# A change to a kernel

A Trainium2 kernel in Tile. Each change is traced through the code before it is run; then its result is given, and at the end why.

## The inputs

From the reference program:

~~~python
D_MODEL = 1024
BATCH = 1
SEQ = 512
DEPTH = 2
N_MIXERS = 4
EXPAND = 2
D_INNER = EXPAND * D_MODEL
EPS = 1e-6
SSD_HEAD_DIM = 64
SSD_HEADS = D_INNER // SSD_HEAD_DIM
SSD_GROUPS = 8
SSD_HPG = SSD_HEADS // SSD_GROUPS
SSD_STATE = 128
SSD_CONV = 5
SSD_CHUNK = 128
SSD_CONV_DIM = D_INNER + 2 * SSD_GROUPS * SSD_STATE
SSD_PROJ = D_INNER + SSD_CONV_DIM + 2 * SSD_HEADS
GLA_HEADS = 4
GLA_DK = D_MODEL // 2 // GLA_HEADS
GLA_DV = D_INNER // GLA_HEADS
GLA_RANK = 16
GLA_NORMALIZER = 16.0
GLA_CHUNK = 64
GLA_QK = GLA_HEADS * GLA_DK
GLA_PROJ = 2 * GLA_QK + 2 * D_INNER + 2 * GLA_RANK
HY_ORDER = 2
HY_SHORT = 3
HY_EMB = 33
HY_BANDS = (HY_EMB - 1) // 2
HY_FFN = 64
HY_INNER = 2
HY_FAST_PCT = 0.3
HY_SLOW_PCT = 1.5
HY_TARGET = 1e-2
HY_PROJ = (HY_ORDER + 2) * D_INNER
HY_FILT = 2 * HY_ORDER * D_INNER
ML_HEADS = 4
ML_DH = D_INNER // ML_HEADS
ML_DK = ML_DH // 2
ML_CONV = 5
ML_CHUNK = 64
ML_PROJ = 3 * D_INNER + 4 * ML_HEADS
DEPTH_2 = 1
CONV_CH = D_MODEL // 2
def setup_inputs(seed=0):
    out = dict(first_inputs(seed))
    for name, value in second_inputs(seed + 1).items():
        if name != "x":
            out[name + "_2"] = value
    return out
def setup_inputs(seed=0):
    import zlib
    import numpy as np
    out = dict(_drawn_inputs(seed))
    spreads = {}
    factors = {'ssd_d': 5.594,
     'ssd_gnorm': 3.005,
     'gla_norm': 3.199,
     'gla_b_gate': 8.0,
     'gla_onorm': 6.421,
     'norm_mix_g_2': 6.617,
     'conv_b_2': 4.364,
     'conv_ln_g_2': 7.59,
     'conv_ln_b_2': 8.0,
     'q_norm_g_2': 8.0,
     'kv_norm_g_2': 8.0,
     'norm_xattn_g_2': 8.0,
     'norm_mem_g_2': 8.0,
     'norm_mlp_g_2': 10.12,
     'final_norm_g_2': 7.969}
    for name, (base, spread) in spreads.items():
        noise = np.random.default_rng([zlib.crc32(name.encode()), seed]).standard_normal(out[name].shape)
        drawn = base * np.exp(spread * noise) if base else spread * noise
        out[name] = jnp.asarray(drawn.astype(out[name].dtype))
    for name, factor in factors.items():
        out[name] = (out[name] * factor).astype(out[name].dtype)
    return out
~~~

## The kernel

This version passes the check below. Parts that the changes do not touch are left out, as marked.

~~~python
import math
import numpy as np
from contextlib import ExitStack, contextmanager
from itertools import chain
import concourse.bass as bass
import concourse.tile as tile
from concourse import mybir
from concourse.masks import make_identity
from concourse._compat import with_exitstack
F32 = mybir.dt.float32
F32R = mybir.dt.float32r
I32 = mybir.dt.int32
# ... lines 13 to 15 left out
PSUM = bass.MemoryType.PSUM
DRAM = bass.MemoryType.DRAM
P = 128
S = 512
NT = 4
D = 1024
KD = 8
# ... lines 23 to 27 left out
class Cols:
    def __init__(self, kb, items):
        self.kb = kb
        self.at = {}
# ... lines 32 to 37 left out
        self.todo = [[] for _ in range(nt)]
# ... lines 39 to 46 left out
    def load(self):
        nc, kb = self.kb.nc, self.kb
# ... lines 49 to 53 left out
        for t, parts in enumerate(self.todo):
            used = max(o + m for o, m, _ in parts)
            ps = kb.psc.tile([P, P], F32, tag="sa", name="colps")
            nc.tensor.transpose(ps[:, :used], raw[:used, t, :], kb.ident[:used, :used])
            nc.scalar.copy(self.cols[:, t * P : t * P + used], ps[:, :used])
# ... lines 59 to 64 left out
    def tile(self, shape, dtype, tag, name):
        return self.pool.tile(shape, dtype, tag=tag, name=name, bufs=self.banks[tag])
class KB:
    def __init__(self, ctx, tc, I, out):
        self.tc, self.nc, self.I, self.out = tc, tc.nc, I, out
# ... lines 70 to 72 left out
        self.wraw = pool("wraw", 2)
        self.wsp = pool("wsp", WSP)
        self.act = pool("act", 1)
        self.pmm = pool("pmm", PMM, space=PSUM)
        self.dram = pool("dram", 1, space=DRAM)
        self.ident = self.const.tile([P, P], F32, name="ident")
        make_identity(nc, self.ident)
# ... lines 80 to 86 left out
    def small_banks(self, ctx, name, **banks):
        self.psc = PsumTags(ctx.enter_context(self.tc.tile_pool(name=name, bufs=1, space=PSUM)), **banks)
    def by_hand(self):
        return self.tc.manual_schedule(engines={self.nc.tensor.engine})
    def early(self):
        return self.tc.high_priority(offset=EARLY)
# ... lines 93 to 104 left out
    def split(self, v):
        nc = self.nc
        k, n = v.shape[1], v.shape[2]
        hi = self.wsp.tile([P, 1024], F32R, tag="wh", name="whi")[:, : k * n].rearrange("p (k n) -> p k n", n=n)
        lo = self.wsp.tile([P, 1024], F32R, tag="wl", name="wlo")[:, : k * n].rearrange("p (k n) -> p k n", n=n)
        with self.early():
            nc.scalar.copy(hi, v)
# ... lines 112 to 118 left out
    def drain(self, steps):
        for _ in steps:
            pass
    def chan(self, *a, **k):
        self.drain(self.chan_steps(*a, **k))
    def chan_steps(self, W, c0, m, emit, xh=None, xl=None, k=KD):
        xh = self.uh if xh is None else xh
        xl = self.ul if xl is None else xl
        n = xh.shape[2]
        per = 2048 // (k * P)
        for i0 in range(0, m, per):
            g = min(per, m - i0)
            raw = self.load_w(W[:, c0 + i0 * P : c0 + (i0 + g) * P], k)
            step = max(1, 1024 // (k * P))
            for j0 in range(0, g, step):
                gg = min(step, g - j0)
                hi, lo = self.split(raw[:, :, j0 * P : (j0 + gg) * P])
                for j in range(gg):
                    ps = self.pmm.tile([P, S], F32, tag="mm", name="mmps")
                    for kk in range(k):
                        self.mm3(ps[:, :n], hi[:, kk, j * P : (j + 1) * P], lo[:, kk, j * P : (j + 1) * P],
                                 xh[:, kk, :], xl[:, kk, :], kk == 0, kk == k - 1)
                        if kk == k - 1:
                            emit(i0 + j0 + j, ps[:, :n])
                        yield
    def tok(self, *a, **k):
        self.drain(self.tok_steps(*a, **k))
    def tok_steps(self, W, c0, emit, xh=None, xl=None, k=KD, width=256):
        xh = self.uh if xh is None else xh
        xl = self.ul if xl is None else xl
        nt = xh.shape[2] // P
        raw = self.load_w(W[:, c0 : c0 + width], k)
        q = max(1, 1024 // width)
        parts = []
        for k0 in range(0, k, q):
            parts.append(self.split(raw[:, k0 : min(k, k0 + q), :]))
        for t in range(nt):
            ps = self.pmm.tile([P, S], F32, tag="mm", name="mmps")
            for kk in range(k):
                hi, lo = parts[kk // q]
                self.mm3(ps[:, :width], xh[:, kk, t * P : (t + 1) * P], xl[:, kk, t * P : (t + 1) * P],
                         hi[:, kk % q, :], lo[:, kk % q, :], kk == 0, kk == k - 1)
                if kk == k - 1:
                    emit(t, ps[:, :width])
                yield
    def hilo(self, hi, lo, src, scale):
        nc = self.nc
        nc.scalar.activation(hi, src, AF.Copy, scale=scale) if not isinstance(scale, float) or scale != 1.0 else nc.scalar.copy(hi, src)
# ... lines 167 to 171 left out
    def sums(self, acc):
        nc = self.nc
        n = acc.shape[1] // P
        ps = self.psc.tile([P, NT, 2], F32, tag="sa", name="stps")
# ... lines 176 to 189 left out
    def row_bcast(self, rs, dst):
        nc = self.nc
        n = rs.shape[1]
        ps = self.psc.tile([P, S], F32, tag="sa", name="rbps")
        for j in range(n):
            nc.tensor.matmul(ps[:, j * P : (j + 1) * P], lhsT=rs[:, j : j + 1].to_broadcast([P, P]), rhs=self.ident,
                             start=True, stop=True)
        nc.scalar.copy(dst, ps[:, : n * P])
# ... lines 198 to 205 left out
    def norm(self, gname, name):
# ... lines 207 to 211 left out
        R = self.const.tile([P, S], F32, tag="R", name="R")
        self.row_bcast(rs, R)
        rh = self.const.tile([P, NT], F32, name=name + "h")
        self.nc.vector.tensor_scalar(out=rh, in0=rs, scalar1=0.5, scalar2=None, op0=ALU.mult)
        return rs, rh, R
    def load_x(self, x, gain, xtile):
# ... lines 218 to 221 left out
        row = [self.act.tile([1, S], F32, tag="nacc", name="xgain", bufs=2) for _ in range(2)]
# ... lines 223 to 228 left out
        for q in range(2):
            ps = self.psc.tile([P, S], F32, tag="sa", name="xgps")
            nc.tensor.matmul(ps, lhsT=self.ones[0:1, :], rhs=row[q], start=True, stop=True)
            g.append(ps)
        for t in range(NT):
            nc.scalar.activation(self.hT[:, 0:2, :], xt[t].rearrange("p (a b) -> p a b", b=S), AF.Square,
                                 accum_out=st[:, 0, t : t + 1])
# ... lines 236 to 238 left out
        for t in range(NT):
            ts = slice(t * P, (t + 1) * P)
            for q in range(2):
# ... lines 242 to 245 left out
                ps = self.psc.tile([P, 4, P], F32, tag="sb", name="xps")
                for k in range(4):
                    nc.tensor.transpose(ps[:, k, :], b[:, k * P : (k + 1) * P], self.ident)
                h, l = self.uh[:, 4 * q : 4 * q + 4, ts], self.ul[:, 4 * q : 4 * q + 4, ts]
                nc.scalar.copy(h, ps)
                nc.vector.tensor_tensor(out=l, in0=ps, in1=h.bitcast(F32), op=ALU.subtract)
        self.xt = xt
    def load_h(self):
        nc, xt = self.nc, self.xt
        for t in range(NT):
            for q in range(2):
                ps = self.psc.tile([P, 4, P], F32, tag="sb", name="xps")
                for k in range(4):
                    nc.tensor.transpose(ps[:, k, :], xt[t][:, (4 * q + k) * P : (4 * q + k + 1) * P], self.ident)
                nc.scalar.copy(self.hT[:, 4 * q : 4 * q + 4, t * P : (t + 1) * P], ps)
    def out_proj(self, *a, **k):
        self.drain(self.out_steps(*a, **k))
    def out_steps(self, W, r0, parts, m0=0, m1=KD, ahead=1):
        nc = self.nc
        ks = [(h, l, i) for h, l in parts for i in range(h.shape[1])]
        k = len(ks)
        per = 2048 // (k * P)
        per = min(per, m1 - m0)
        step = min(per, 1024 // (k * P))
        split, raw = {}, {}
        def weights(m):
            i0, j0 = (m - m0) // per, (m - m0) // step
            if i0 not in raw:
                c = m0 + i0 * per
                raw[i0] = self.load_w(W[r0 : r0 + k * P, c * P : (c + per) * P], k)
            if j0 not in split:
                o = (j0 * step - i0 * per) * P
                split[j0] = self.split(raw[i0][:, :, o : o + step * P])
            j = (m - m0) % step
            return (w[:, :, j * P : (j + 1) * P] for w in split[j0])
        groups = [range(m0, m0 + ahead)] + [range(m, m + 1) for m in range(m0 + ahead, m1)]
        for ms in groups:
            tiles = {}
            for kk, (yh, yl, i) in enumerate(ks):
                for m in ms:
                    hi, lo = weights(m)
                    if kk == 0:
                        tiles[m] = self.pmm.tile([P, S], F32, tag="mm", name="ops")
                    self.mm3(tiles[m], hi[:, kk, :], lo[:, kk, :], yh[:, i, :], yl[:, i, :], kk == 0, kk == k - 1)
                    if kk == k - 1:
                        nc.vector.tensor_tensor(out=self.hT[:, m, :], in0=tiles[m], in1=self.hT[:, m, :], op=ALU.add)
                    yield
def rope_tables(kb, tmp):
    nc, I = kb.nc, kb.I
# ... lines 295 to 324 left out
    kb.sin = kb.const.tile(shp, F32, name="rsin")
    kb.cos = kb.const.tile(shp, F32, name="rcos")
# ... lines 327 to 332 left out
class SSD:
    G = 8
    def __init__(self, kb):
        self.kb = kb
        self.nc = kb.nc
        I = kb.I
        self.W = I["ssd_w_in"][0]
        self.Wo = I["ssd_w_out"][0]
    def prepare(self, ctx):
        kb, nc, I = self.kb, self.nc, self.kb.I
        kb.small_banks(ctx, "ssdp", sa=2, sb=3)
# ... lines 344 to 350 left out
        kb, nc, c = self.kb, self.nc, self.p1
# ... lines 352 to 357 left out
        kb.gg = kb.const.tile([P, KD], F32, name="gg")
        nc.vector.tensor_tensor(out=kb.gg, in0=kb.cols.cols[:, a : a + KD], in1=kb.cols.cols[:, b : b + KD], op=ALU.mult)
    def steps(self):
        kb, nc, I = self.kb, self.nc, self.kb.I
# ... lines 362 to 369 left out
        for i, (sg, op) in enumerate(((1, ALU.is_ge), (-1, ALU.is_ge), (-1, ALU.is_gt), (1, ALU.is_gt))):
            nc.gpsimd.affine_select(out=tri[:, i, :], in_=tri[:, i, :], pattern=[[sg, P]], compare_op=op, fill=0.0,
# ... lines 372 to 375 left out
        ps = kb.pmm.tile([64, S], F32, tag="mm", name="dtps")
# ... lines 377 to 379 left out
        nc.scalar.copy(xc, ps)
        pt = kb.psc.tile([P, NT, 64], F32, tag="sb", name="dtt")
        for j in range(NT):
            nc.tensor.transpose(pt[:, j, :], xc[:, j * P : (j + 1) * P], kb.ident[:64, :64])
        wk = c.tile([P, 6, NT * 64], F32, tag="sa", name="stw")
# ... lines 385 to 387 left out
        nc.vector.tensor_tensor(out=r3(xd), in0=pt, in1=row(0), op=ALU.add)
        nc.scalar.activation(ta, xd, AF.Abs)
        nc.scalar.activation(ta, ta, AF.Exp, scale=-1.0)
        nc.scalar.activation(rows[:, 1, :], rows[:, 1, :], AF.Exp)
        nc.vector.tensor_scalar(out=tb, in0=ta, scalar1=2.0, scalar2=None, op0=ALU.add)
        nc.vector.reciprocal(tb, tb)
# ... lines 394 to 402 left out
        pc = kb.psc.tile([64, NT, P], F32, tag="sb", name="cumc")
# ... lines 404 to 408 left out
        nc.scalar.copy(cum, pc)
# ... lines 410 to 413 left out
        for i in range(2):
            ps = kb.psc.tile([P, NT, 64], F32, tag="sb", name="cumt")
# ... lines 416 to 418 left out
        pe = kb.psc.tile([P, NT, 64], F32, tag="sb", name="etps")
        nc.tensor.matmul(pe, lhsT=kb.ones, rhs=r3(la), start=True, stop=True)
        self.nlb, self.ec, self.wt, self.et = (c.tile([P, NT, 64], F32, name=nm) for nm in ("nlb", "ec", "wt", "etb"))
        nc.scalar.activation(self.ec, sums[0], AF.Exp)
        nc.scalar.activation(self.wt, sums[1], AF.Exp)
        nc.scalar.activation(self.et, pe, AF.Exp)
# ... lines 425 to 428 left out
    def conv(self, ct, ps, acc):
        kb, nc = self.kb, self.nc
# ... lines 431 to 434 left out
        nc.scalar.copy(xp[:, 2 : S + 2], ps)
        nc.scalar.activation(acc, xp[:, 2 : S + 2], AF.Identity, scale=w(2), bias=self.cw[:, 160 + ct : 161 + ct])
# ... lines 437 to 441 left out
    def project_xbc(self, g):
        kb, nc = self.kb, self.nc
# ... lines 444 to 450 left out
        kb.chan(self.W, 2048 + 2048 + 128 * g, 1, xbc("B", 16 + g))
        kb.chan(self.W, 2048 + 3072 + 128 * g, 1, xbc("C", 24 + g))
        kb.chan(self.W, 2048 + 256 * g, 2, xbc("x", 2 * g))
        return dict(g=g, B=outs["B", 0], C=outs["C", 0], x=[outs["x", 0], outs["x", 1]])
    def transposes(self, st):
        kb, nc = self.kb, self.nc
        xt = st["xt"] = self.p2.tile([P, NT, 256], F32, tag="xtok", name="xtok")
        bt = st["bt"] = self.p2.tile([P, NT, P], F32, tag="btok", name="btok", bufs=1)
        for src, dst in ((st["B"], bt), (st["x"][0], xt[:, :, 0:P]), (st["x"][1], xt[:, :, P:])):
            ps = kb.psc.tile([P, NT, P], F32, tag="sa", name="xtp")
            for t in range(NT):
                nc.tensor.transpose(ps[:, t, :], src[:, t * P : (t + 1) * P], kb.ident)
            nc.scalar.copy(dst, ps)
    def project_z(self, st):
        kb, nc = self.kb, self.nc
# ... lines 466 to 470 left out
        kb.tok(self.W, 256 * st["g"], z)
    def decays(self, st):
        kb, nc = self.kb, self.nc
        h0 = 4 * st["g"]
        st["m"] = []
        for h in range(4):
            es = []
            for d in range(2):
# ... lines 479 to 482 left out
                nc.gpsimd.affine_select(out=e, in_=e, pattern=[[0, NT], [sg, P]], compare_op=ALU.is_ge, fill=-BIG,
                                        base=0, channel_multiplier=-sg)
                for c in range(NT):
                    nc.scalar.activation(e[:, c, :], e[:, c, :], AF.Exp, bias=self.nlb[:, c, row : row + 1])
# ... lines 487 to 489 left out
    def scan_a(self, st):
        kb, nc = self.kb, self.nc
# ... lines 492 to 494 left out
        cb = kb.psc.tile([P, NT, P], F32, tag="sa", name="cbps")
# ... lines 496 to 498 left out
        nc.scalar.copy(cbs, cb)
        sa = st["sa"] = self.p1.tile([P, NT, S], F32, tag="sa", name="sa")
        def delta(c, d0, d1):
# ... lines 502 to 506 left out
            ps = kb.psc.tile([P, 2, 256], F32, tag="sa", name="dsps")
# ... lines 508 to 513 left out
        L = lambda c: sa[:, c, 0:256]
        Rr = lambda c: sa[:, c, 256:512]
        d0 = delta(0, 0, 1)
        nc.scalar.copy(L(1), d0[:, 0, :])
        d3 = delta(3, 1, 2)
        nc.scalar.copy(Rr(2), d3[:, 1, :])
# ... lines 520 to 527 left out
    def scan_b(self, st):
        kb, nc = self.kb, self.nc
        g, xt, C, sa, zs, ms = (st[k] for k in ("g", "xt", "C", "sa", "zs", "m"))
# ... lines 531 to 536 left out
        for c in range(NT):
# ... lines 538 to 541 left out
            cs = kb.psc.tile([P, 2, 256], F32, tag="sa" if end else "sb", name="csps")
            nc.tensor.matmul(cs[:, d0:d1, :], lhsT=C[:, c * P : (c + 1) * P],
                             rhs=sa[:, c, :].rearrange("p (d n) -> p d n", d=2)[:, d0:d1, :], start=True, stop=True)
# ... lines 545 to 552 left out
            yp = kb.psc.tile([P, 256], F32, tag="sb", name="yps")
# ... lines 554 to 559 left out
            nc.scalar.activation(ti[:, 0, :], y, AF.Square, accum_out=ss[:, c : c + 1])
        st["ss"] = ss
    def scan_c(self, st):
        kb, nc = self.kb, self.nc
# ... lines 564 to 571 left out
        for i in range(2):
            ps = kb.psc.tile([P, S], F32, tag="sb", name="ytp")
            for c in range(NT):
                nc.tensor.transpose(ps[:, c * P : (c + 1) * P], yg[:, c, i * P : (i + 1) * P], kb.ident)
            kb.hilo(yh[:, i, :], yl[:, i, :], ps, kb.cols("ssd_gnorm", 2 * g + i))
        return yh, yl
    def run(self):
        kb = self.kb
        with ExitStack() as ctx:
# ... lines 581 to 583 left out
            def out(g0, n, m0=0, m1=KD):
                kb.out_proj(self.Wo, g0 * 256, [ys[g] for g in range(g0, g0 + n)], m0, m1)
# ... lines 586 to 604 left out
class GLA:
    def __init__(self, kb):
        self.kb = kb
# ... lines 608 to 610 left out
    def prepare(self, ctx):
        kb, nc, I = self.kb, self.nc, self.kb.I
        kb.small_banks(ctx, "glap", sa=2, sb=3)
# ... lines 614 to 622 left out
        nc.vector.tensor_scalar(out=self.w2, in0=kb.ident, scalar1=1.0, scalar2=None, op0=ALU.add)
        self.low = c.tile([P, P], F32, name="low")
        nc.gpsimd.memset(self.low, 1.0)
        nc.gpsimd.affine_select(out=self.low, in_=self.low, pattern=[[-1, P]], compare_op=ALU.is_gt, fill=0.0,
                                base=0, channel_multiplier=1)
        self.rs, self.rh, self.R = kb.norm("gla_norm", "rs_gla")
# ... lines 629 to 633 left out
        ps = kb.pmm.tile([32, S], F32, tag="mm", name="glps")
# ... lines 635 to 638 left out
        nc.gpsimd.tensor_tensor(out=self.gl, in0=self.gl, in1=self.R[:32], op=ALU.mult)
    def gates(self, h):
        kb, nc = self.kb, self.nc
# ... lines 642 to 645 left out
        for d in range(2):
            b = kb.cols("gla_b_gate", 4 * d + h)
            ps = kb.psc.tile([P, S], F32, tag="sa", name="lgps")
            nc.tensor.matmul(ps, lhsT=self.wg[:, d, h * P : (h + 1) * P], rhs=self.gl, start=True, stop=True)
            nc.scalar.activation(e[:, d, :], ps, AF.Abs, bias=b)
            pss.append(ps)
        nc.scalar.activation(e, e, AF.Exp, scale=-1.0)
        nc.scalar.activation(e, e, AF.Ln, bias=1.0)
        for d in range(2):
# ... lines 655 to 673 left out
            nc.scalar.activation(w[:, o], w[:, o], AF.Exp, scale=1.0 / 16)
# ... lines 675 to 677 left out
    def project(self, h):
        kb, nc = self.kb, self.nc
        q = self.p1.tile([P, S], F32, tag="q", name="q")
        k = self.p1.tile([P, S], F32, tag="k", name="k")
        def ev(dst, sc):
            def f(i, ps):
                if h == 0:
                    nc.vector.tensor_scalar(out=dst, in0=ps, scalar1=sc, scalar2=None, op0=ALU.mult)
                    nc.gpsimd.tensor_tensor(out=dst, in0=dst, in1=self.R, op=ALU.mult)
                else:
                    nc.vector.scalar_tensor_tensor(out=dst, in0=ps, scalar=sc, in1=self.R, op0=ALU.mult, op1=ALU.mult)
            return f
        kb.chan(self.W, 128 * h, 1, ev(q, 128 ** -0.5))
        kb.chan(self.W, 512 + 128 * h, 1, ev(k, 1.0))
        cms, ws = self.gates(h)
        qg, kg = [], []
        for d in range(2):
            for src, sc, dst, nm in ((q, 1.0 / 16, qg, "qg"), (k, -1.0 / 16, kg, "kg")):
                t = self.p1.tile([P, S], F32, tag=f"{nm}{d}", name=nm)
                nc.scalar.activation(t, cms[d], AF.Exp, scale=sc)
# ... lines 698 to 700 left out
        def values(j):
            def vf(t, ps):
                nc.scalar.activation(v[:, t, 256 * j : 256 * (j + 1)], ps, AF.Copy, scale=self.rs[:, t : t + 1])
            kb.tok(self.W, 1024 + 512 * h + 256 * j, vf)
        kt = []
        for d in range(2):
            values(d)
            ps = kb.psc.tile([P, NT, P], F32, tag="sa", name="ktp")
            cs = range(0, 3) if d == 0 else range(1, 4)
            for c in cs:
                nc.tensor.transpose(ps[:, c, :], kg[d][:, c * P : (c + 1) * P], kb.ident)
            t = self.p1.tile([P, NT, P], F32, tag=f"kt{d}", name="kt")
            nc.scalar.copy(t[:, cs[0] : cs[-1] + 1, :], ps[:, cs[0] : cs[-1] + 1, :])
            kt.append(t)
        return dict(h=h, qg=qg, kg=kg, kt=kt, v=v, ws=ws)
    def project_z(self, st):
        kb, nc = self.kb, self.nc
        h = st["h"]
        zs = self.p1.tile([P, NT, S], F32, tag="zs", name="zs")
        for j in range(2):
# ... lines 721 to 725 left out
            kb.tok(self.W, 3072 + 512 * h + 256 * j, zf)
        st["zs"] = zs
    def scan_a(self, st):
        kb, nc = self.kb, self.nc
        h, qg, kg, kt, v, ws = (st[n] for n in ("h", "qg", "kg", "kt", "v", "ws"))
        aps = []
        for d in range(2):
            ps = kb.psc.tile([P, NT, P], F32, tag="sa", name="atp")
# ... lines 734 to 742 left out
        for i in range(3):
            for d in range(2):
                c, n = (i, i + 1) if d == 0 else (3 - i, 2 - i)
                ps = kb.psc.tile([P, S], F32, tag="sa", name="dsp")
# ... lines 747 to 756 left out
    def scan_b(self, st):
        kb, nc = self.kb, self.nc
        qg, v, zs, att, T = (st[n] for n in ("qg", "v", "zs", "att", "T"))
        yg = self.p1.tile([P, NT, S], F32, tag="yg", name="yg")
        for c in range(NT):
            cs = slice(c * P, (c + 1) * P)
            ps = kb.psc.tile([P, S], F32, tag="sb", name="op")
# ... lines 764 to 769 left out
            nc.scalar.activation(sq, ps, AF.Square, accum_out=ss[:, 0:1])
# ... lines 771 to 776 left out
    def scan_c(self, st):
        kb, nc, yg = self.kb, self.nc, st["yg"]
        outs = []
        for i2 in range(2):
            yh = self.p2.tile([P, 2, S], F32R, tag="yh", name="yh", bufs=2)
            yl = self.p2.tile([P, 2, S], F32R, tag="yl", name="yl", bufs=2)
            for i in range(2):
                ps = kb.psc.tile([P, S], F32, tag="sb", name="ytp")
                j = 2 * i2 + i
                for c in range(NT):
                    nc.tensor.transpose(ps[:, c * P : (c + 1) * P], yg[:, c, j * P : (j + 1) * P], kb.ident)
# ... lines 788 to 790 left out
    def run(self):
        kb = self.kb
        with ExitStack() as ctx:
            self.prepare(ctx)
            for h in range(4):
# ... lines 796 to 799 left out
                if h > 0:
                    kb.out_proj(self.Wo, (h - 1) * 512, parts, 0, cut)
                self.scan_b(st)
                if h == 3:
                    kb.out_proj(self.Wo, (h - 1) * 512, parts, cut, KD)
                parts = self.scan_c(st)
            kb.out_proj(self.Wo, 3 * 512, parts)
NEG = -3.0e38
NG0 = 6
NG1 = 8
class Stack:
    def __init__(self, tiles):
        self.tiles = tiles
# ... lines 813 to 816 left out
class Block:
    def __init__(self, kb):
        self.kb = kb
        self.nc = kb.nc
        self.W = kb.I["w_in_2"][0]
    def prepare(self, ctx):
        kb, nc, I = self.kb, self.nc, self.kb.I
        kb.small_banks(ctx, "blkp", sa=2, sb=2, so=1)
# ... lines 825 to 829 left out
        nc.gpsimd.affine_select(out=self.cb, in_=self.cb, pattern=[[-1, P]], compare_op=ALU.is_ge, fill=NEG,
                                base=0, channel_multiplier=1)
    def enter(self):
        kb, nc = self.kb, self.nc
        acc = [kb.act.tile([P, S], F32, tag="nacc", name="nacc", bufs=2) for _ in range(2)]
        for k in range(KD):
            kb.hilo(kb.uh[:, k, :], kb.ul[:, k, :], kb.hT[:, k, :], kb.gg[:, k : k + 1])
            kb.squares(kb.hT[:, k, :], acc[0], k == 0)
            kb.squares(kb.hT[:, k, :], acc[1], k == 0, kb.cols("final_norm", k))
        s1, s2 = kb.sums(acc[0]), kb.sums(acc[1])
        st = kb.const.tile([P, 4, NT], F32, name="enst")
        ms, r1, m2, r2 = (st[:, i, :] for i in range(4))
        nc.vector.tensor_scalar(out=ms, in0=s1, scalar1=1.0 / D, scalar2=EPS, op0=ALU.mult, op1=ALU.add)
        kb.power(r1, ms)
        nc.vector.tensor_tensor(out=m2, in0=r1, in1=r1, op=ALU.mult)
        nc.vector.tensor_tensor(out=m2, in0=s2, in1=m2, op=ALU.mult)
        nc.vector.tensor_scalar(out=m2, in0=m2, scalar1=1.0 / D, scalar2=EPS, op0=ALU.mult, op1=ALU.add)
        kb.power(r2, m2)
        nc.vector.tensor_tensor(out=r2, in0=r2, in1=r1, op=ALU.mult)
        self.R = kb.const.tile([P, S], F32, tag="R", name="R")
        kb.row_bcast(r2, self.R)
        R1 = kb.act.tile([P, S], F32, tag="nacc", name="R1", bufs=2)
        kb.row_bcast(r1, R1)
        with kb.later(400):
            for k in range(KD):
                nc.vector.scalar_tensor_tensor(out=kb.hT[:, k, :], in0=kb.hT[:, k, :], scalar=kb.cols("final_norm", k),
                                               in1=R1, op0=ALU.mult, op1=ALU.mult)
    def memory(self):
        kb, nc, I = self.kb, self.nc, self.kb.I
        ss = self.pb.tile([P, 4], F32, name="mss")
        self.mh = self.pb.tile([P, KD, 256], F32R, tag="ch", name="mh")
        self.ml = self.pb.tile([P, KD, 256], F32R, tag="cl", name="ml")
        self.xk = self.pb.tile([P, 4, 256], F32, name="xk")
        self.xv = self.pb.tile([P, 2, S], F32, name="xv")
        mt = kb.wraw.tile([P, 2, D], F32, tag="w", name="memt")
        nc.sync.dma_start(mt, I["mem_2"][0].rearrange("(t p) d -> p t d", p=P))
        for t in range(2):
            nc.scalar.activation(self.xv, mt[:, t, :].rearrange("p (k n) -> p k n", n=S), AF.Square, accum_out=ss[:, t : t + 1])
        nc.vector.tensor_scalar(out=ss[:, 0:2], in0=ss[:, 0:2], scalar1=1.0 / D, scalar2=EPS, op0=ALU.mult, op1=ALU.add)
        kb.power(ss[:, 2:4], ss[:, 0:2])
        for t in range(2):
            nc.vector.tensor_scalar(out=mt[:, t, :], in0=mt[:, t, :], scalar1=ss[:, 2 + t : 3 + t], scalar2=None, op0=ALU.mult)
        for k in range(KD):
            ps = kb.psc.tile([P, 256], F32, tag="sa", name="mtp")
            for t in range(2):
                nc.tensor.transpose(ps[:, t * P : (t + 1) * P], mt[:, t, k * P : (k + 1) * P], kb.ident)
            kb.hilo(self.mh[:, k, :], self.ml[:, k, :], ps, kb.cols("norm_mem", k))
# ... lines 877 to 887 stand in the diff
        def fa(i, ps):
            nc.gpsimd.memset(z[:, 0:30], 0.0)
            nc.vector.tensor_tensor(out=z[:, 30:], in0=ps, in1=self.R, op=ALU.mult)
        def fg(i, ps):
            if j < 1:
                g = self.pa.tile([P, S], F32, tag="PT", name="cg", bufs=2)
            elif j < 3:
                g = kb.act.tile([P, S], F32, tag="nacc", name="cg", bufs=2)
            else:
                g = self.pb.tile([P, S], F32, tag="cg", name="cg")
            nc.vector.tensor_tensor(out=g, in0=ps, in1=self.R, op=ALU.mult)
            nc.scalar.activation(g, g, AF.Tanh, scale=0.5)
            nc.vector.scalar_tensor_tensor(out=z[:, 30:], in0=g, scalar=1.0, in1=z[:, 30:], op0=ALU.add, op1=ALU.mult)
            self.conv_tile(j, z)
        yield from kb.chan_steps(W, 128 * j, 1, fa)
        yield from kb.chan_steps(W, 512 + 128 * j, 1, fg)
    def project(self):
        kb, nc, I, W = self.kb, self.nc, self.kb.I, self.W
        self.cq = self.pa.tile([P, 3, S], F32, tag="kt", name="cq")
        self.ckv = self.pa.tile([P, 2, S], F32, tag="vt", name="ckv")
        def lat(dst):
            return lambda i, ps: nc.vector.tensor_tensor(out=dst[:, i, :], in0=ps, in1=self.R, op=ALU.mult)
        kb.chan(W, 1024, 3, lat(self.cq))
        kb.chan(W, 1408, 2, lat(self.ckv))
        raw = kb.wraw.tile([P, KD, 32], F32, tag="w", name="krraw")
        nc.sync.dma_start(raw, W[:, 1664:1696].rearrange("(k p) n -> p k n", p=P))
        hi, lo = kb.split(raw)
        ps = kb.pmm.tile([32, S], F32, tag="mm", name="krps")
        for k in range(KD):
            kb.mm3(ps, hi[:, k, :], lo[:, k, :], kb.uh[:, k, :], kb.ul[:, k, :], k == 0, k == KD - 1)
        self.kr = self.pa.tile([32, S], F32, tag="PT", name="kr", bufs=2)
        nc.vector.tensor_tensor(out=self.kr, in0=ps, in1=self.R[:32], op=ALU.mult)
    def gates(self, i0, n):
        kb, nc = self.kb, self.nc
        def f(i, ps):
            if i0 + i < NG1:
                g = self.p1.tile([P, S], F32, tag="gt", name="gt", bufs=NG1)
            else:
                g = self.pb.tile([P, S], F32, tag="gt", name="gt", bufs=16 - NG1)
            nc.vector.tensor_tensor(out=g, in0=ps, in1=self.R, op=ALU.mult)
            nc.scalar.activation(g, g, AF.Tanh, scale=0.5)
            self.gt[i0 + i] = g
        return kb.chan_steps(self.W, 1696 + P * i0, n, f)
    def conv_tile(self, j, z):
        kb, nc = self.kb, self.nc
        if j == 0:
# ... lines 934 to 937 left out
        acc = self.ca[j] = (self.p1 if j < 3 else self.pb).tile([P, S], F32, name=f"cacc{j}")
        w = lambda i: self.cw[:, 4 * i + j : 4 * i + j + 1]
        nc.scalar.activation(acc, z[:, 30:], AF.Identity, scale=w(30), bias=kb.cols("conv_b_2", j))
# ... lines 941 to 943 left out
    def conv_norm(self):
        kb, nc = self.kb, self.nc
        sm = self.pb.tile([P, S], F32, tag="cg", name="csum")
# ... lines 947 to 949 left out
        ps = kb.psc.tile([P, S], F32, tag="sa", name="cmps")
        nc.tensor.matmul(ps, lhsT=kb.ones, rhs=sm, start=True, stop=True)
# ... lines 952 to 957 left out
        R = self.pb.tile([P, S], F32, tag="cg", name="Rln")
        kb.row_bcast(rs, R)
# ... lines 960 to 963 left out
        self.ch = self.pb.tile([P, 4, S], F32R, tag="ch", name="ch")
        self.cl = self.pb.tile([P, 4, S], F32R, tag="cl", name="cl")
        for j in range(4):
            c = self.ca[j]
            nc.vector.tensor_tensor(out=c, in0=c, in1=R, op=ALU.mult)
            th = self.pb.tile([P, S], F32, tag="zp", name="lnth", bufs=2)
            nc.scalar.activation(th, c, AF.Tanh, scale=gb[:, j : j + 1], bias=gb[:, 4 + j : 5 + j])
            nc.scalar.activation(c, c, AF.Identity, scale=gb[:, j : j + 1], bias=gb[:, 4 + j : 5 + j])
            nc.vector.scalar_tensor_tensor(out=c, in0=th, scalar=1.0, in1=c, op0=ALU.add, op1=ALU.mult)
            kb.hilo(self.ch[:, j, :], self.cl[:, j, :], c, 1.0)
    def latents(self):
        kb, nc, I = self.kb, self.nc, self.kb.I
# ... lines 976 to 982 left out
        h, l = (self.p1.tile([P, 3, S], F32R, tag=t, name="latq") for t in ("oh", "ol"))
# ... lines 984 to 987 left out
        for j in range(3):
            def f(t, ps, j=j):
                nc.scalar.activation(qf[:, t, 256 * j : 256 * (j + 1)], ps, AF.Copy, scale=rqs[:, t : t + 1])
            kb.tok(I["w_uq_2"][0], 256 * j, f, xh=h, xl=l, k=3)
        h, l = (Stack([self.p1.tile([P, S], F32R, tag="gt", name="latkv", bufs=NG1) for _ in range(2)]) for _ in range(2))
# ... lines 993 to 995 left out
        for j in range(4):
# ... lines 997 to 1000 left out
            kb.tok(I["w_ukv_2"][0], 256 * j, f, xh=h, xl=l, k=2)
        ps = kb.psc.tile([P, NT, 32], F32, tag="sa", name="krtp")
        for t in range(NT):
            nc.tensor.transpose(ps[:, t, :], self.kr[:, t * P : (t + 1) * P], kb.ident[:32, :32])
# ... lines 1005 to 1017 left out
        ps = kb.psc.tile([96, S], F32, tag="sa", name="krp")
        for t in range(NT):
            nc.tensor.matmul(ps[64:96, t * P : (t + 1) * P], lhsT=kro[:, t, :], rhs=kb.ident, start=True, stop=True)
        for i in range(2):
            nc.scalar.copy(self.kT[i][64:96, :], ps[64:96, :])
# ... lines 1023 to 1034 left out
    def softmax(self, ps, n, dst):
        nc = self.nc
        mx = self.p1.tile([P, 3], F32, tag="smx", name="smx", bufs=4)
        nc.vector.tensor_reduce(out=mx[:, 0:1], in_=ps, axis=mybir.AxisListType.X, op=ALU.max, negate=True)
        nc.scalar.activation(dst, ps, AF.Exp, bias=mx[:, 0:1], accum_out=mx[:, 1:2])
        nc.vector.reciprocal(mx[:, 2:3], mx[:, 1:2])
        nc.scalar.activation(dst, dst, AF.Copy, scale=mx[:, 2:3])
    def attend(self, fill):
        kb, nc = self.kb, self.nc
        self.oh = self.p1.tile([P, 4, S], F32R, tag="oh", name="oh")
        self.ol = self.p1.tile([P, 4, S], F32R, tag="ol", name="ol")
        qT, prob, op = {}, {}, {}
        def other(n):
            for _ in range(n):
                next(fill, None)
        def turn(h):
            if h > 7:
                return
            qT[h] = self.pa.tile([96, S], F32, tag="qT", name="qT", bufs=2)
            for src, dst in ((self.qt, qT[h]), (self.kt, self.kT[h % 2][0:64, :])):
                n = dst.shape[0]
                ps = kb.psc.tile([96, S], F32, tag="sb", name="qtp")
                for t in range(NT):
                    nc.tensor.transpose(ps[:n, t * P : (t + 1) * P], src[:, t, h, :], kb.ident)
                nc.scalar.copy(dst, ps[:n])
        def score(h, i):
            if h > 7:
                return
            n = (i + 1) * P
            ps = kb.psc.tile([P, S], F32, tag="sa", name="scp")
            nc.tensor.matmul(ps[:, :n], lhsT=qT[h][:, i * P : (i + 1) * P], rhs=self.kT[h % 2][:, :n], start=True, stop=True)
            nc.vector.tensor_tensor(out=ps[:, i * P : n], in0=ps[:, i * P : n], in1=self.cb, op=ALU.add)
            prob[h, i] = self.pa.tile([P, n], F32, tag=f"P{i}", name="P", bufs=2)
            self.softmax(ps[:, :n], n, prob[h, i])
        def value(h, js):
            out = []
            for j in js:
                ps = kb.psc.tile([P, S], F32, tag="sb", name="ptp")
                for i in range(j, NT):
                    nc.tensor.transpose(ps[:, i * P : (i + 1) * P], prob[h, i][:, j * P : (j + 1) * P], kb.ident)
                pt = self.pa.tile([P, S], F32, tag="PT", name="PT", bufs=2)
                nc.scalar.copy(pt[:, j * P :], ps[:, j * P :])
                out.append((j, pt))
            return out
        def weigh(h, pts):
            hp, hh = h // 2, h % 2
            if hp not in op:
                op[hp] = kb.psc.tile([P, S], F32, tag="so", name="ops")
            for j, pt in pts:
                nc.tensor.matmul(op[hp][64 * hh : 64 * hh + 64, j * P :], lhsT=self.vt[:, j, h, :], rhs=pt[:, j * P :],
                                 start=j == 0, stop=j == NT - 1)
            if hh == 1 and pts[-1][0] == NT - 1:
                kb.hilo(self.oh[:, hp, :], self.ol[:, hp, :], op[hp], 1.0)
        with kb.by_hand():
            turn(0)
            other(2)
            turn(1)
            other(2)
            for h in range(-1, 8):
                score(h + 1, 0)
                score(h + 1, 1)
                if h >= 0:
                    p = value(h, (0, 1))
                other(3)
                if h >= 0:
                    weigh(h, p)
                    p = value(h, (2, 3))
                other(2)
                score(h + 1, 2)
                score(h + 1, 3)
                if h >= 0:
                    weigh(h, p)
                other(2)
                turn(h + 3)
                other(2)
    def merge(self):
        kb, nc, I = self.kb, self.nc, self.kb.I
        mh, ml = kb.uh, kb.ul
        def fm(i, ps):
            g = self.gt[8 + i]
            nc.vector.scalar_tensor_tensor(out=g, in0=g, scalar=1.0, in1=ps, op0=ALU.add, op1=ALU.mult)
        def fc(i, ps):
            g = self.gt[i]
            nc.vector.scalar_tensor_tensor(out=g, in0=g, scalar=1.0, in1=ps, op0=ALU.add, op1=ALU.mult)
            nc.gpsimd.tensor_tensor(out=g, in0=g, in1=self.gt[8 + i], op=ALU.add)
            kb.hilo(mh[:, i, :], ml[:, i, :], g, 0.5)
        kb.chan(I["w_mla_out_2"][0], 0, KD, fm, xh=self.oh, xl=self.ol, k=4)
        kb.chan(I["w_conv_out_2"][0], 0, KD, fc, xh=self.ch, xl=self.cl, k=4)
        kb.out_proj(I["w_out_2"][0], 0, [(mh, ml)])
    def cross(self):
# ... lines 1125 to 1150 stand in the diff
        r2 = self.pc.tile([P, NT], F32, name="r2")
        nc.vector.tensor_tensor(out=r2, in0=rs, in1=rs, op=ALU.mult)
        ht = self.pc.tile([P, NT, D], F32, name="ht")
        fg = self.pc.tile([P, D], F32, name="fg")
        nc.scalar.dma_start(fg, I["final_norm_g_2"].partition_broadcast(P))
        for t in range(NT):
            for q in range(2):
                ps = kb.psc.tile([P, S], F32, tag="sb", name="htp")
                for j in range(4):
                    nc.tensor.transpose(ps[:, j * P : (j + 1) * P], kb.hT[:, 4 * q + j, t * P : (t + 1) * P], kb.ident)
                nc.scalar.copy(ht[:, t, q * S : (q + 1) * S], ps)
        W1, W2 = I["w_mlp1_2"][0], I["w_mlp2_2"][0]
        def up(q):
            fh = self.pc.tile([P, KD, S], F32R, tag="fh", name="ffh", bufs=2)
            fl = self.pc.tile([P, KD, S], F32R, tag="fl", name="ffl", bufs=2)
            def f(i, ps):
                r = self.pc.tile([P, S], F32, tag="rl", name="rl", bufs=2)
                nc.scalar.activation(r, ps, AF.Relu)
                nc.vector.tensor_tensor(out=r, in0=r, in1=r, op=ALU.mult)
                kb.hilo(fh[:, i, :], fl[:, i, :], r, 1.0)
            kb.chan(W1, 1024 * q, KD, f)
            return fh, fl
        def down(q, ff):
            for n in range(4):
                def f(t, ps, n=n):
                    o = ht[:, t, 256 * n : 256 * (n + 1)]
                    nc.vector.scalar_tensor_tensor(out=o, in0=ps, scalar=r2[:, t : t + 1], in1=o, op0=ALU.mult, op1=ALU.add)
                    if q == 3 and n == 3:
                        self.finish(t, ht, fg)
                kb.tok(W2[1024 * q : 1024 * (q + 1), :], 256 * n, f, xh=ff[0], xl=ff[1])
        prev = None
        for q in range(4):
            cur = up(q)
            if prev is not None:
                down(q - 1, prev)
            prev = cur
        down(3, prev)
    def finish(self, t, ht, fg):
        kb, nc = self.kb, self.nc
        ss = self.pc.tile([P, 2], F32, tag="fss", name="fss", bufs=2)
        sq = self.pc.tile([P, D], F32, tag="rl", name="fsq", bufs=2)
        nc.scalar.activation(sq, ht[:, t, :], AF.Square, accum_out=ss[:, 0:1])
        nc.vector.tensor_scalar(out=ss[:, 0:1], in0=ss[:, 0:1], scalar1=1.0 / D, scalar2=EPS, op0=ALU.mult, op1=ALU.add)
        nc.gpsimd.tensor_tensor(out=ss[:, 1:2], in0=ss[:, 0:1], in1=kb.mhalf[:, 0:1], op=ALU.pow)
        nc.vector.scalar_tensor_tensor(out=ht[:, t, :], in0=ht[:, t, :], scalar=ss[:, 1:2], in1=fg, op0=ALU.mult, op1=ALU.mult)
        nc.sync.dma_start(kb.out[t * P : (t + 1) * P, :], ht[:, t, :])
    def run(self):
        kb = self.kb
        with ExitStack() as ctx:
            self.prepare(ctx)
            self.gt = {}
            with ExitStack() as cx:
                self.pa = cx.enter_context(kb.tc.tile_pool(name="blkA", bufs=1))
                self.enter()
                self.project()
                kb.drain(self.conv_in(0))
                self.latents()
                kb.drain(self.gates(0, 2))
                fill = chain(self.conv_in(1), self.gates(2, NG0 - 2), self.conv_in(2), self.gates(NG0, NG1 - NG0))
                self.attend(fill)
                kb.drain(fill)
            self.pb = ctx.enter_context(kb.tc.tile_pool(name="blkB", bufs=1))
            kb.drain(self.conv_in(3))
# ... lines 1214 to 1220 stand in the diff
        with ExitStack() as ctx:
            kb.small_banks(ctx, "mlpp", sa=2, sb=3)
            self.pc = ctx.enter_context(kb.tc.tile_pool(name="blkC", bufs=1))
            self.mlp()
def rows(ap):
    return ap.rearrange("(t p) -> t p", p=P)
@with_exitstack
def kernel_body(ctx: ExitStack, tc: tile.TileContext, I: dict, out: bass.AP):
    kb = KB(ctx, tc, I, out)
    items = [
        ("ssd_conv_w", I["ssd_conv_w"][0].rearrange("j (t p) -> (j t) p", p=P), 160),
        ("ssd_conv_b", rows(I["ssd_conv_b"][0]), 32),
        ("ssd_gnorm", rows(I["ssd_gnorm"][0]), 16),
        ("gla_norm", rows(I["gla_norm"][0]), 8),
        ("gla_b_gate", I["gla_b_gate"][0].rearrange("d (t p) -> (d t) p", p=P), 8),
        ("gla_onorm", rows(I["gla_onorm"][0]), 4),
        ("final_norm", rows(I["final_norm"]), 8),
        ("norm_mix", rows(I["norm_mix_g_2"][0]), 8),
        ("conv_b_2", rows(I["conv_b_2"][0]), 4),
        ("ln_g", rows(I["conv_ln_g_2"][0]), 4),
        ("ln_b", rows(I["conv_ln_b_2"][0]), 4),
        ("q_norm", rows(I["q_norm_g_2"][0]), 3),
        ("kv_norm", rows(I["kv_norm_g_2"][0]), 2),
        ("norm_xattn", rows(I["norm_xattn_g_2"][0]), 8),
        ("norm_mem", rows(I["norm_mem_g_2"][0]), 8),
        ("norm_mlp", rows(I["norm_mlp_g_2"][0]), 8),
        ("conv_w_2", I["conv_w_2"][0].rearrange("j (t p) -> (j t) p", p=P), 124),
    ]
    kb.cols = Cols(kb, items)
    SSD(kb).run()
    GLA(kb).run()
    Block(kb).run()
_INS = ["x", "ssd_norm", "ssd_w_in", "ssd_conv_w", "ssd_conv_b", "ssd_dt_bias", "ssd_a_log", "ssd_d", "ssd_gnorm",
        "ssd_w_out", "gla_norm", "gla_w_in", "gla_w_gate", "gla_b_gate", "gla_onorm", "gla_w_out", "final_norm",
        "mem_2", "positions_2", "norm_mix_g_2", "w_in_2", "conv_w_2", "conv_b_2", "conv_ln_g_2", "conv_ln_b_2",
        "w_conv_out_2", "q_norm_g_2", "w_uq_2", "kv_norm_g_2", "w_ukv_2", "w_mla_out_2", "w_out_2", "norm_xattn_g_2",
        "norm_mem_g_2", "w_xq_2", "w_xkv_2", "w_xo_2", "norm_mlp_g_2", "w_mlp1_2", "w_mlp2_2", "final_norm_g_2"]
def kernel(**inputs):
    import concourse.bacc as _bacc
    from concourse.bass_utils import run_bass_kernel_spmd as _run
    nc = _bacc.Bacc("TRN2", target_bir_lowering=False, num_devices=1)
    arrays, aps = {}, {}
    for name in _INS:
        a = np.ascontiguousarray(inputs[name])
        arrays[f"in_{name}_dram"] = a
        aps[name] = nc.dram_tensor(f"in_{name}_dram", a.shape, mybir.dt.from_np(a.dtype), kind="ExternalInput").ap()
    out = nc.dram_tensor("out_0_dram", (S, D), F32, kind="ExternalOutput").ap()
# ... lines 1268 to 1271 left out
~~~

## The check

Each version is built for the chip and then run in the instruction-level simulator with its race detector on. The run must end, and the outputs must be finite and agree with the reference within bounds. A version can fail by a data race, a semaphore race, a deadlock, NaN or inf, wrong values, a read of memory that it has not written, or a refusal by the build. The simulator fills memory that was never written with NaN and refuses most reads of bytes that still belong to an earlier tile. Tile gives a tile its slot at its first write; tiles of one tag take their slots in the order in which the code first writes them, while other ready work may be reordered; a deadlock over slots is found when the kernel is built.

## Change 1, to the kernel above

~~~diff
--- before.py
+++ after.py
@@ -877,11 +877,10 @@
     def memory_keys(self):
         kb, nc = self.kb, self.nc
         kb.chan(kb.I["w_xkv_2"][0], 0, 4, lambda i, ps: nc.scalar.copy(self.xk[:, i, :], ps), xh=self.mh, xl=self.ml)
-    def memory_values(self):
-        kb, nc = self.kb, self.nc
-        for j in range(2):
-            kb.tok(kb.I["w_xkv_2"][0], 512 + 256 * j,
-                   lambda t, ps, j=j: nc.scalar.copy(self.xv[:, t, 256 * j : 256 * (j + 1)], ps), xh=self.mh, xl=self.ml)
+    def memory_values(self, j):
+        kb, nc = self.kb, self.nc
+        return kb.tok_steps(kb.I["w_xkv_2"][0], 512 + 256 * j,
+                            lambda t, ps: nc.scalar.copy(self.xv[:, t, 256 * j : 256 * (j + 1)], ps), xh=self.mh, xl=self.ml)
     def conv_in(self, j):
         kb, nc, W = self.kb, self.nc, self.W
         z = (self.p1 if j < 3 else self.pb).tile([P, 30 + S], F32, tag="zp", name="zp", bufs=2)
@@ -1125,26 +1124,81 @@
         kb, nc, I = self.kb, self.nc, self.kb.I
         _, _, R = kb.norm("norm_xattn", "rs_x")
         xq = self.pb.tile([P, 4, S], F32, tag="ch", name="xq")
-        kb.chan(I["w_xq_2"][0], 0, 4, lambda i, ps: nc.vector.scalar_tensor_tensor(
-            out=xq[:, i, :], in0=ps, scalar=128.0 ** -0.5, in1=R, op0=ALU.mult, op1=ALU.mult))
         oh = self.p1.tile([P, 4, S], F32R, tag="oh", name="xoh")
         ol = self.p1.tile([P, 4, S], F32R, tag="ol", name="xol")
-        for h in range(4):
-            pt = [kb.psc.tile([P, S], F32, tag="sb", name="xptp") for _ in range(2)]
-            for i in range(NT):
-                ps = kb.psc.tile([P, 256], F32, tag="sa", name="xsp")
-                nc.tensor.matmul(ps, lhsT=xq[:, h, i * P : (i + 1) * P], rhs=self.xk[:, h, :], start=True, stop=True)
-                pb = self.pb.tile([P, 256], F32, tag="xP", name="xP", bufs=2)
-                self.softmax(ps, 256, pb)
-                for j in range(2):
-                    nc.tensor.transpose(pt[j][:, i * P : (i + 1) * P], pb[:, j * P : (j + 1) * P], kb.ident)
-            op = kb.pmm.tile([P, S], F32, tag="mm", name="xop")
+        fill = chain(kb.chan_steps(I["w_xq_2"][0], 0, 4, lambda i, ps: nc.vector.scalar_tensor_tensor(
+            out=xq[:, i, :], in0=ps, scalar=128.0 ** -0.5, in1=R, op0=ALU.mult, op1=ALU.mult)),
+            kb.out_steps(I["w_xo_2"][0], 0, [(oh, ol)], ahead=3))
+        prob, pt = {}, {}
+        def other(n):
+            for _ in range(n):
+                next(fill, None)
+        def score(h, i):
+            if h > 3:
+                return
+            ps = kb.psc.tile([P, 2, 256], F32, tag="sa", name="xsp")
             for j in range(2):
-                ptS = self.pb.tile([P, S], F32, tag="gt", name="xPT", bufs=16 - NG1)
-                nc.scalar.copy(ptS, pt[j])
-                nc.tensor.matmul(op, lhsT=self.xv[:, j, h * P : (h + 1) * P], rhs=ptS, start=j == 0, stop=j == 1)
+                c = (2 * i + j) * P
+                nc.tensor.matmul(ps[:, j, :], lhsT=xq[:, h, c : c + P], rhs=self.xk[:, h, :], start=True, stop=True)
+            pb = prob[h, i] = self.pb.tile([P, 2, 256], F32, tag="gt", name="xP", bufs=16 - NG1)
+            mx = self.pb.tile([P, 3, 2], F32, name="xmx", bufs=4)
+            nc.vector.tensor_reduce(out=mx[:, 0, :], in_=ps, axis=mybir.AxisListType.X, op=ALU.max, negate=True)
+            for j in range(2):
+                nc.scalar.activation(pb[:, j, :], ps[:, j, :], AF.Exp, bias=mx[:, 0, j : j + 1], accum_out=mx[:, 1, j : j + 1])
+            nc.vector.reciprocal(mx[:, 2, :], mx[:, 1, :])
+            for j in range(2):
+                nc.vector.tensor_scalar(out=pb[:, j, :], in0=pb[:, j, :], scalar1=mx[:, 2, j : j + 1], scalar2=None, op0=ALU.mult)
+        def turn(h, i):
+            if i == 0:
+                pt[h] = [kb.psc.tile([P, S], F32, tag="sb", name="xptp") for _ in range(2)]
+            for j in range(2):
+                c = (2 * i + j) * P
+                for m in range(2):
+                    nc.tensor.transpose(pt[h][m][:, c : c + P], prob[h, i][:, j, m * P : (m + 1) * P], kb.ident)
+            if i == 1:
+                for m in range(2):
+                    t = self.pb.tile([P, S], F32, tag="gt", name="xPT", bufs=16 - NG1)
+                    nc.scalar.copy(t, pt[h][m])
+                    pt[h][m] = t
+        def weigh(h):
+            op = kb.psc.tile([P, S], F32, tag="so", name="xop")
+            for m in range(2):
+                nc.tensor.matmul(op, lhsT=self.xv[:, m, h * P : (h + 1) * P], rhs=pt[h][m], start=m == 0, stop=m == 1)
             kb.hilo(oh[:, h, :], ol[:, h, :], op, 1.0)
-        kb.out_proj(I["w_xo_2"][0], 0, [(oh, ol)])
+        with kb.by_hand():
+            other(10)
+            score(0, 0)
+            score(0, 1)
+            other(8)
+            turn(0, 0)
+            score(1, 0)
+            other(2)
+            turn(0, 1)
+            score(1, 1)
+            other(4)
+            turn(1, 0)
+            weigh(0)
+            other(2)
+            score(2, 0)
+            turn(1, 1)
+            other(2)
+            score(2, 1)
+            other(2)
+            weigh(1)
+            other(2)
+            turn(2, 0)
+            turn(2, 1)
+            score(3, 0)
+            score(3, 1)
+            other(3)
+            weigh(2)
+            other(3)
+            turn(3, 0)
+            turn(3, 1)
+            other(2)
+            weigh(3)
+            other(1)
+        kb.drain(fill)
     def mlp(self):
         kb, nc, I = self.kb, self.nc, self.kb.I
         rs, _, _ = kb.norm("norm_mlp", "rs_m")
@@ -1214,7 +1268,8 @@
             self.memory()
             kb.drain(self.gates(NG1, 16 - NG1))
             self.memory_keys()
-            self.memory_values()
+            for j in range(2):
+                kb.drain(self.memory_values(j))
             self.conv_norm()
             self.merge()
             self.cross()
~~~

### Trace

1. The diff in its order.
   - `memory_values(self, j)`: returns a `tok_steps` generator for one 256-column half. It touches `self.xv`, `mh`/`ml` and tags `w`, `wh`, `wl`, `mm`.
   - `cross`, head: the `w_xq_2` projection and the `w_xo_2` projection (`ahead=3`) become one chained generator `fill`.
   - `score`: PSUM tag `sa` tile `[P, 2, 256]`, SBUF tag `gt` tile `[P, 2, 256]`, new `xmx` `[P, 3, 2]` with 4 bufs. Tag `xP` goes away.
   - `turn`: two `sb` banks per head, copied into two `gt` tiles. `weigh`: accumulates in tag `so` instead of `mm`.
   - A hand-written TensorE order under `kb.by_hand()`, then `kb.drain(fill)`.
   - `run`: drains `memory_values(0)` and `memory_values(1)`.

2. `memory_values`. Does the lambda see the right `j`? It closes over the method's parameter, so each call has its own `j`. `xh` is `[P, KD, 256]`, so `nt = 2`, and `emit(t, ...)` fills `xv[:, 0:2, 256*j : 256*(j+1)]`. Both halves are drained before `conv_norm`. All of `xv` is written, as before.

3. Step counts of `fill`, first part. `chan_steps` with `m=4`, `k=8` yields 8 times per output tile. The emit for tile h comes before the yield of step 8(h+1): steps 8, 16, 24, 32. Counts at the scores:
   - `other(10)` then `score(0, 0)`: 10 ≥ 8.
   - `other(8)` gives 18, then `score(1, 0)`: 18 ≥ 16.
   - +2, +4, +2 gives 26, then `score(2, 0)`: 26 ≥ 24.
   - +2, +2, +2 gives 32, then `score(3, 0)`: exactly 32.
   Is tile 3 really emitted on the 32nd `next`? `if kk == k - 1: emit(...)` stands before `yield`, so the 32nd `next` returns after the emit. `xq[:, 3, :]` is written in time, with no step to spare.

4. Step counts, second part. `out_steps` has four `ks`, and its first group is `range(0, 3)`. Steps 33 to 35 are kk=0 for m=0,1,2 and read `oh[:, 0, :]`; `weigh(0)` came long before. After `weigh(2)`, `other(3)` gives kk=1, reading `oh[:, 1, :]` from `weigh(1)`. Then `other(2)` gives kk=2 for m=0,1, reading head 2 from `weigh(2)`. After `weigh(3)`, `other(1)` gives kk=2, m=2. The drain starts at kk=3, which reads head 3. Every read of `oh`/`ol` follows its write in the code.

5. Weight slots with `ahead=3`. `per = 2048 // 512 = 4` and `step = min(4, 2) = 2`, so m=0,1 use `split[0]` and m=2,3 use `split[1]`. Both stay live through group 0. Do the slots suffice? `WSP` is left out, but `tok_steps` with k=8, width 256 holds two splits across its whole loop, so at least two exist. `split[2]` first appears at m=4, when the last use of `split[0]` has been written (m=1, kk=3). No cycle. Raw tiles: `raw[0]` is used last at m=2, `raw[1]` at m=4; `wraw` has 2.

6. The `mm` banks. Group 0 holds three accumulations open at once: `tiles[0]`, `tiles[1]`, `tiles[2]`. With only two slots, `tiles[2]` would wait for a release behind kk=3 of `tiles[0]`, which stands after it in the TensorE order. `PMM` is among the lines left out. The named banks are sa=2, sb=3 in SSD, GLA and MLP, and 2+2+1 here: five in each phase out of eight, leaving room for three. The value itself is not printed. `weigh` no longer takes an `mm` slot, and steps 33 on come after the last `chan_steps` tile, whose emit is a VectorE read that depends on no later TensorE work. With three slots this closes.

7. Small PSUM tags.
   - `sa`, 2 slots: each score tile is one full 2 KiB bank; its slot frees after its second Exp, which depends on no later TensorE instruction.
   - `sb`, 2 slots: taken in `turn(h, 0)`, freed by the copies in `turn(h, 1)`. The written order is turn 00, 01, 10, 11, 20, 21, 30, 31, so no head opens before the earlier one closes.
   - `so`, 1 slot: `attend` is past, and `weigh` frees it with `hilo`. `mlpp` is opened after this block.

8. Accumulation bits. In `score`, the j=1 matmul with `start=True` clears the bits of the whole bank, including the half of j=0. The Trainium skill's page on PSUM says that bits and not data are cleared, and the j=0 group is a single finished matmul. The scores survive. Likewise transposes never accumulate. `op` has m=0 start and m=1 stop with no other write to that bank in between. The three open `mm` groups are in separate tiles, hence separate banks.

9. The `gt` ring, 8 slots. Its earlier users are gates 8 to 15, last read by `fc` in `merge`. First writes in order: P00, P01, P10, T0a, T0b, P11, P20, T1a, T1b, P21, T2a, T2b, P30, P31, T3a, T3b. Ninth, T1b, takes P00's slot, read last in `turn(0, 0)`. P21 takes P01's (`turn(0, 1)`), T2a P10's (`turn(1, 0)`), T2b T0a's and P30 T0b's (`weigh(0)`), P31 P11's (`turn(1, 1)`), T3a T1a's and T3b T1b's (`weigh(1)`). Each release comes earlier in the TensorE order. Sizes agree: 512 fp32 in either shape.

10. Statistics. `tensor_reduce` over X on `[P, 2, 256]` yields `[P, 2]`, matching `mx[:, 0, :]`. Row 1 is filled by both `accum_out` writes before `reciprocal` reads it; row 2 scales each half. All three rows are written before being read. VectorE reads one PSUM input, and the scalars are `[P, 1]` fp32. `xmx` has no tag but keeps one name and variable for its tile; with 4 buffers its readers are ACT and VectorE work of the same score, so rotation cannot wait on later TensorE work. Removing two 1 KiB `xP` slots exceeds its growth.

11. Values. Column `c = (2 * i + j) * P` picks query tile 2i+j in both `score` and `turn`; `m` picks keys m·128 onward, matching `xv[:, m, ...]`. `weigh(h)` always follows `turn(h, 1)`, so `pt[h][m]` is by then the SBUF copy. `weigh(0)` after `turn(1, 0)` does not matter, since `pt` is keyed by head.

12. Tags `ch`, `oh`, `ol`: does a late first write hit old readers? Those readers are in `merge`, written earlier, and `xq` is first written at step 8. `hT` is changed only from kk=3, after `norm` has made its operands. Leaving `by_hand` with three open groups keeps each tile's matmul chain by its own writes, and m=3 waits only for kk=3 work already traced.

13. Weighing. No printed line gives a fault. The riskiest access is the read of `xq[:, 3, :]` at exactly 32 steps, closed by the emit before the `yield`. What remains is the unprinted `PMM`, which must be three; a two there would give a deadlock in group 0. The bank budget points to three, so a pass is forecast.

Verdict before the run: it passes the check (chance of passing: 87 in 100).

### Result

The version passed the check.

## Why change 1 passed

A near version deadlocked:

~~~text
DeadlockException: Deadlock detected!
Tile ch_11152 (needed by I-11159, InstTensorCopy from kernel.py::166) is waiting for a slot of tag 'ch' (without tag= or offset=, a tile's tag is its name) of pool 'blkB' (bufs=1); all of that tag's slots are held by mh_10610.
Tile whi_11472 (needed by I-11474, InstTensorCopy from kernel.py::111) is waiting for a slot of tag 'wh' of pool 'wsp' (bufs=4); all of that tag's slots are held by whi_11316, whi_11354, whi_11394, whi_11432.
Tile wraw_11594 (needed by I-11595, InstDMACopy from kernel.py::103) is waiting for a slot of tag 'w' of pool 'wraw' (bufs=2); all of that tag's slots are held by wraw_11470, wraw_11532.
[cut]
~~~

From that version to this one:

~~~diff
--- before.py
+++ after.py
@@ -1128,5 +1128,5 @@
         ol = self.p1.tile([P, 4, S], F32R, tag="ol", name="xol")
         fill = chain(kb.chan_steps(I["w_xq_2"][0], 0, 4, lambda i, ps: nc.vector.scalar_tensor_tensor(
-            out=xq[:, i, :], in0=ps, scalar=128.0 ** -0.5, in1=R, op0=ALU.mult, op1=ALU.mult)), self.memory_values(1),
+            out=xq[:, i, :], in0=ps, scalar=128.0 ** -0.5, in1=R, op0=ALU.mult, op1=ALU.mult)),
             kb.out_steps(I["w_xo_2"][0], 0, [(oh, ol)], ahead=3))
         prob, pt = {}, {}
@@ -1170,23 +1170,33 @@
             score(0, 0)
             score(0, 1)
-            other(6)
-            for h in range(3):
-                other(2)
-                turn(h, 0)
-                score(h + 1, 0)
-                other(2)
-                turn(h, 1)
-                score(h + 1, 1)
-                other(2)
-                if h > 0:
-                    weigh(h - 1)
-                other(10 if h == 2 else 2)
-            turn(3, 0)
+            other(8)
+            turn(0, 0)
+            score(1, 0)
+            other(2)
+            turn(0, 1)
+            score(1, 1)
+            other(4)
+            turn(1, 0)
+            weigh(0)
+            other(2)
+            score(2, 0)
+            turn(1, 1)
+            other(2)
+            score(2, 1)
+            other(2)
+            weigh(1)
+            other(2)
+            turn(2, 0)
+            turn(2, 1)
+            score(3, 0)
+            score(3, 1)
             other(3)
-            turn(3, 1)
             weigh(2)
             other(3)
+            turn(3, 0)
+            turn(3, 1)
+            other(2)
             weigh(3)
-            other(6)
+            other(1)
         kb.drain(fill)
     def mlp(self):
@@ -1259,5 +1269,6 @@
             kb.drain(self.gates(NG1, 16 - NG1))
             self.memory_keys()
-            kb.drain(self.memory_values(0))
+            for j in range(2):
+                kb.drain(self.memory_values(j))
             self.conv_norm()
             self.merge()
~~~

The version holds because every read of `mh` and `ml` is written before `conv_norm` first writes `self.ch` and `self.cl`. `memory` makes `mh` and `ml` in `blkB` under tags `ch` and `cl`; `conv_norm` takes the same tags for `self.ch` and `self.cl`, and `cross` takes `ch` again for `xq`. The pool has `bufs=1`. The lines that keep it right are `for j in range(2):` and `kb.drain(self.memory_values(j))`, which stand before `self.conv_norm()`.

The near version drained only `self.memory_values(0)` there and put `self.memory_values(1)` into `fill` in `cross`. That generator reads `xh=self.mh, xl=self.ml`, so `mh` stayed live past `conv_norm`. Its later matmuls come after `merge`, which needs `self.ch`, which needs the slot of `mh`. The message names this pair: `ch_11152`, needed by an InstTensorCopy, waits for tag `ch` of `blkB`, held by `mh_10610`. The waits of `whi_11472` and `wraw_11594` are likely work stopped behind it.

The rule, a tag's slot is reused only after its holder's last access, comes from the message and the stated slot rules. Within `cross`, the hand-written order also holds: the 32nd `next` emits `xq[:, 3, :]` before `score(3, 0)`, and each reused `gt` slot is released earlier in that order.

On a chip. No chip run of this version is shown, and a pass in the simulator leaves that open.

The trace in hindsight. The forecast was right. Step 2 decided it with "Both halves are drained before `conv_norm`", but it tied this only to `xv` being filled and did not name the shared tag `ch`. Step 12 looked at that tag and named only the readers in `merge`, passing over `mh`.
Step 5 is false in "raw[0] is used last at m=2, raw[1] at m=4": with `step = 2`, `raw[1]` is loaded at m=4 and read again for `split[3]` at m=6.
Step 8's "transposes never accumulate" goes beyond its support: the Trainium skill's PSUM page says so only for 1- or 2-byte elements, and these are fp32.
Step 6 guessed `PMM` from the bank budget; the clean build supports at least three slots. Step 5's floor of two for `WSP` is settled by `bufs=4` in the message.

To carry over. When a projection is turned into a generator and run later, list the tags of the tiles it reads and check that no tile of the same single-slot tag is first written, and needed, before its last step.
